# A change to a kernel

A Trainium2 kernel in raw Bass for eight cores. Each change is traced through the code before it is run; then its result is given, and at the end why.

## The inputs

From the reference program:

~~~python
D_MODEL = 1024
BATCH = 8
SEQ = 2048
DEPTH = 1
DEC_BATCH = 16
DEC_SEQ = 16
PAST_LEN = 4096
CHUNK = 64
WINDOW = 128
WIN_CHUNKS = WINDOW // CHUNK
N_HEADS = 16
N_KV_HEADS = 4
HEAD_DIM = 64
GROUP_REP = N_HEADS // N_KV_HEADS
ATTN_WIDTH = N_HEADS * HEAD_DIM
KV_WIDTH = N_KV_HEADS * HEAD_DIM
POOL_WINDOWS = (2, 4, 8, 16)
N_POOL_GROUPS = len(POOL_WINDOWS)
POOL_WIDTH = D_MODEL
POOL_GROUP = POOL_WIDTH // N_POOL_GROUPS
POOL_HIST = max(POOL_WINDOWS) - 1
N_BUCKETS = 32
MAX_DISTANCE = 128
EPS = 1e-6
NEG_INF = -1e30
SPLIT_SIZES = (ATTN_WIDTH, KV_WIDTH, KV_WIDTH, ATTN_WIDTH, POOL_WIDTH, POOL_WIDTH, D_MODEL, D_MODEL)
IN_WIDTH = sum(SPLIT_SIZES)
def setup_inputs(seed: int = 0) -> dict:
    key = jax.random.key(seed)
    ks = jax.random.split(key, 16)
    def nrm(k, shape, scale):
        return jax.random.normal(k, shape, jnp.float32) * scale
    return {
        "x_prompt": nrm(ks[0], (BATCH, SEQ, D_MODEL), 1.0),
        "x_sample": nrm(ks[1], (DEC_BATCH, DEC_SEQ, D_MODEL), 1.0),
        "state_attn_k": nrm(ks[2], (DEPTH, DEC_BATCH, WINDOW, N_KV_HEADS, HEAD_DIM), 1.0),
        "state_attn_v": nrm(ks[3], (DEPTH, DEC_BATCH, WINDOW, N_KV_HEADS, HEAD_DIM), 1.0),
        "state_pool": nrm(ks[4], (DEPTH, DEC_BATCH, POOL_HIST, POOL_WIDTH), 1.0),
        "norm_gain": 1.0 + nrm(ks[5], (DEPTH, D_MODEL), 0.1),
        "w_in": nrm(ks[6], (DEPTH, D_MODEL, IN_WIDTH), D_MODEL ** -0.5),
        "q_norm_gain": 1.0 + nrm(ks[7], (DEPTH, HEAD_DIM), 0.1),
        "k_norm_gain": 1.0 + nrm(ks[8], (DEPTH, HEAD_DIM), 0.1),
        "attn_sinks": nrm(ks[9], (DEPTH, N_HEADS), 1.0),
        "rel_bias": nrm(ks[10], (N_BUCKETS, N_HEADS), 0.5),
        "pool_w": nrm(ks[11], (DEPTH, N_POOL_GROUPS, POOL_GROUP, POOL_GROUP), POOL_GROUP ** -0.5),
        "pool_scale": 1.0 + nrm(ks[12], (DEPTH, POOL_WIDTH), 0.1),
        "w_attn_br": nrm(ks[13], (DEPTH, ATTN_WIDTH, D_MODEL), ATTN_WIDTH ** -0.5),
        "w_pool_br": nrm(ks[14], (DEPTH, POOL_WIDTH, D_MODEL), POOL_WIDTH ** -0.5),
        "w_out": nrm(ks[15], (DEPTH, D_MODEL, D_MODEL), D_MODEL ** -0.5),
    }
~~~

## The kernel

This version passes the check below. Parts that the changes do not touch are left out, as marked.

~~~python
from contextlib import ExitStack
import math
import numpy as np
import concourse.bass as bass
import concourse.mybir as mybir
from concourse.bass_utils import run_bass_kernel_spmd
F32 = mybir.dt.float32
BF16 = mybir.dt.bfloat16
ALU = mybir.AluOpType
AF = mybir.ActivationFunctionType
NCORES = 8
SEQ = 2048
D = 1024
NT = SEQ // 128
NTOK = SEQ + 32
# ... lines 16 to 35 stand in the diff
    return slice(t * 128, min((t + 1) * 128, NTOK))
class Banks:
# ... lines 38 to 40 left out
    def rot(self, lo, n):
        self.i += 1
        return self.use(lo + self.i % n)
    def use(self, b):
        self.n[b] += 1
        return (b, self.n[b])
def plan():
    bk = Banks()
# ... lines 49 to 73 stand in the diff
    for c in range(NCH):
        nxt = NEW_TILES[c + 1] if c + 1 < NCH else []
        old = NEW_TILES[c][3:] if c == 0 else NEW_TILES[c]
        for n, (typ, i) in enumerate([("k", 0), ("k", 1), ("q", 0), ("q", 1), ("q", 2), ("q", 3)]):
            unit(typ, i, c)
            for t in nxt[n:n + 1]:
                step("xa", t)
            for t in old[n:n + 1]:
                values(t)
            if n >= 2:
# ... lines 84 to 130 stand in the diff
        if t == 0 and kt == 0:
            return
        bs = []
        for _ in range(2):
# ... lines 135 to 166 stand in the diff
def build_program():
    nc = bass.Bass("TRN2", target_bir_lowering=False, dynamic_dma_scratch_size=2048)
    def din(name, shape):
        return nc.dram_tensor(name, shape, F32, kind="ExternalInput").ap()
    def dout(name, shape):
        return nc.dram_tensor(name, shape, F32, kind="ExternalOutput").ap()
    x = din("x", [NTOK, D])
    xT = din("xT", [10, 128, 4 * CH])
    wts = din("wts", [NBLK, 128, 1024])
# ... lines 176 to 185 left out
    yT = dout("yT", [10, 128, 4 * CH])
# ... lines 187 to 191 left out
    po = dout("po", [128, 8, 3, 15])
    scr = nc.dram_tensor("scr", [16, 128 * 384], F32, kind="Internal").ap()
    steps = plan()
    with ExitStack() as es:
        def sb(name, shape, dt):
            return es.enter_context(nc.sbuf_tensor(name, shape, dt))
        def sem(name):
            return es.enter_context(nc.semaphore(name))
        hT = sb("hT", [128, 8, NTOK], BF16)
        qm = sb("qm", [128, 8, NTOK], BF16)
# ... lines 202 to 207 stand in the diff
        invc = sb("invc", [128, 8, 16], F32)
        esink = sb("esink", [128, 8], F32)
        st = sb("st", [128, NT + 1, 4], F32)
        pout = sb("pout", [128, 8, 3, 15], F32)
# ... lines 212 to 219 stand in the diff
            o = off[0]
            off[0] += n_f32
            return arena[:, o:o + n_f32]
        kT = carve(2080).bitcast(BF16).rearrange("p (b n) -> p b n", b=2)
        vv = carve(2304).bitcast(BF16).rearrange("p (t c) -> p t c", t=18)
        E = carve(2048).bitcast(BF16).rearrange("p (a h q) -> p a h q", a=2, h=16)
        kTst = carve(256).bitcast(BF16).rearrange("p (s b k) -> p s b k", s=2, b=2)
# ... lines 227 to 242 stand in the diff
        hp = gaf[:, 0:2048].bitcast(BF16).rearrange("p (i c) -> p i c", i=4)
        junk = gaf[:, 2048:2560].bitcast(BF16)
# ... lines 245 to 254 left out
        pb = [es.enter_context(nc.psum_tensor("pb%d" % i, [128, 512], F32)) for i in range(8)]
        filled = [sem("filled%d" % i) for i in range(8)]
# ... lines 257 to 264 stand in the diff
        inv_in = sem("inv_in")
        cm_in = sem("cm_in")
        ones_done = sem("ones_done")
        gain_done = sem("gain_done")
        esink_done = sem("esink_done")
        stat = sem("stat")
        hp_done = sem("hp_done")
# ... lines 272 to 278 left out
        e_exp = sem("e_exp")
        e_done = sem("e_done")
        st_in = sem("st_in")
        hist_sem = sem("hist_sem")
        o_state = sem("o_state")
        pt_full = sem("pt_full")
        rd_done = sem("rd_done")
        o_done = sem("o_done")
        ain = sem("ain")
        halo = sem("halo")
        sums = sem("sums")
        pu_mix = sem("pu_mix")
        po_done = sem("po_done")
        po_sent = sem("po_sent")
        mTd = sem("mTd")
        block = es.enter_context(nc.Block())
        at = {}
        for kind, a, banks, blocks in steps:
            at[(kind,) + a] = banks
        def full(key, i=-1):
            b, u = at[key][i]
            return filled[b], u
# ... lines 301 to 317 stand in the diff
                n_score[a] = len(owner)
                owner += [a[0:3], a[0:3]]
        def ring_block(blk):
# ... lines 321 to 323 left out
        def key_tile(t, sq, kb, kt, hf):
# ... lines 325 to 329 left out
            if kt == 0:
                return kTst[h, sq, kb, :], vst[:, sq, g], 128
            return kT[h, kb, SEQ + 16 * sq:SEQ + 16 * sq + 16], vv[0:16, NT + sq, g], 16
        NX = NT + 1
# ... lines 334 to 339 stand in the diff
                x_load(e, t)
            e.dma_start(out=pars[:, :], in_=par).then_inc(par_in, 16)
# ... lines 342 to 345 left out
            e.dma_start(out=invc[:, :, :], in_=cINV.rearrange("p (a b) -> p a b", a=8)).then_inc(inv_in, 16)
            for kind, a, banks, blocks in steps:
# ... lines 348 to 352 left out
                elif kind == "toeplitz":
# ... lines 354 to 364 left out
                    e.dma_start(out=kn, in_=kf).then_inc(kv_sent, 16)
                    e.wait_ge(vo_done, 3)
# ... lines 367 to 434 stand in the diff
                        if c < NCH - 1:
# ... lines 436 to 449 stand in the diff
                        e.wait_ge(sums, ns)
                        e.tensor_tensor(out=A[:, :, 8:L], in0=B[:, :, 8:L], in1=B[:, :, 4:L - 4], op=ALU.add).then_inc(sums, 1)
                        ns += 1
                    if w >= 16:
                        e.wait_ge(sums, ns)
                        e.tensor_tensor(out=B[:, :, 16:L], in0=A[:, :, 16:L], in1=A[:, :, 8:L - 8], op=ALU.add).then_inc(sums, 1)
                        ns += 1
                    if c == 0:
                        F = A if g in (0, 2) else B
# ... lines 459 to 474 stand in the diff
            e.dma_start(out=g_row, in_=ng).then_inc(gain_in, 16)
            for kind, a, banks, blocks in steps:
                if kind == "gain":
                    for i in range(2):
                        b, u = banks[i]
                        e.wait_ge(filled[b], u)
                        e.activation(out=gain_bc[:, i * 512:(i + 1) * 512], in_=pb[b][:, :], func=AF.Copy).then_inc(emptied[b], 1)
# ... lines 482 to 503 left out
                elif kind == "qb":
# ... lines 505 to 507 left out
                    if i > 4:
                        e.wait_ge(*gone(("qa",) + units[i - 5]))
                    e.activation(out=rst[:, i % 4, :], in_=pb[b][:, 0:CH], func=AF.Ln, bias=EPS).then_inc(emptied[b], 1)
                    e.wait_ge(emptied[b], u)
                    e.activation(out=rst[:, i % 4, :], in_=rst[:, i % 4, :], func=AF.Exp, scale=-0.5).then_inc(rs_done, 1)
                elif kind == "gate":
# ... lines 514 to 520 stand in the diff
                    dst = (ga if typ == "ag" else gp)[:, i, cols(c)]
                    e.activation(out=dst, in_=pb[b][:, 0:CH], func=AF.Silu).then_inc(emptied[b], 1)
                elif kind == "bias":
                    for i, (ab, hh) in enumerate(((0, 0), (0, 1), (1, 0), (1, 1))):
                        e.wait_ge(toe, 16 * 4)
                        e.activation(out=E[:, ab, hh * 8:(hh + 1) * 8, :].rearrange("p h q -> p (h q)"), in_=est[:, i, :], func=AF.Exp).then_inc(e_exp, 1)
                elif kind == "sc":
                    t, sq, kb, kt = a
                    q0, nq = item_shape(t, sq)
                    for hf in range(2):
                        b, u = banks[hf]
# ... lines 532 to 540 stand in the diff
                    b, u = banks[1]
                    n_n += 1
                    e.wait_ge(filled[b], u)
# ... lines 544 to 551 left out
                    ins.then_inc(emptied[b], 1)
                    e.wait_ge(emptied[b], u)
                    e.activation(out=ds[:, 0:4 * nq], in_=ds[:, 0:4 * nq], func=AF.Exp, scale=-1.0).then_inc(rd_done, 1)
                elif kind == "pu":
# ... lines 556 to 564 stand in the diff
                    Uj = U[:, it % 3, j, :]
                    if c < NCH - 1:
                        e.activation(out=Uj[:, 16:16 + CH], in_=pb[b][:, 0:CH], func=AF.Copy).then_inc(emptied[b], 1)
# ... lines 568 to 592 stand in the diff
            for kind, a, banks, blocks in steps:
                if kind == "xa":
# ... lines 595 to 609 left out
                elif kind == "v":
                    t, sq = a
# ... lines 612 to 618 left out
                elif kind == "qb":
                    typ, i, c = a
# ... lines 621 to 628 left out
                    dst = kT[:, i, cols(c)] if typ == "k" else qm[:, i, cols(c)]
# ... lines 630 to 635 left out
                elif kind == "sc":
                    t, sq, kb, kt = a
                    q0, nq = item_shape(t, sq)
                    for hf in range(2):
                        b, u = banks[hf]
                        n = n_score[a] + hf
                        nk = key_tile(t, sq, kb, kt, hf)[2]
                        g = 2 * kb + hf
                        e.wait_ge(emptied[b], u)
# ... lines 645 to 651 stand in the diff
                    q0, nq = item_shape(t, sq)
                    b, u = banks[0]
# ... lines 654 to 656 left out
                    e.tensor_tensor(out=ds, in0=pb[b][:, 0:4 * nq], in1=ds, op=ALU.mult).then_inc(emptied[b], 1)
                    e.wait_ge(emptied[b], u)
                    if n_n == 1:
# ... lines 660 to 669 stand in the diff
                    n = CH if c < NCH - 1 else 384
                    ins = e.scalar_tensor_tensor(out=mixed[:, it % 2, :, 0:n], in0=F[:, :, 16:16 + n], scalar=1.0 / w, in1=U[:, it % 3, :, 16:16 + n], op0=ALU.mult, op1=ALU.subtract)
                    if c == NCH - 1:
# ... lines 673 to 676 left out
                    ins.then_inc(pu_mix, 1)
                elif kind == "pool":
                    it, g, c = a
                    for ob in range(2):
                        b, u = banks[ob]
                        blk = 2 * g + ob
# ... lines 683 to 688 stand in the diff
                        b, u = banks[w]
                        e.wait_ge(filled[b], u)
                        e.wait_ge(*gone(("gm", jb, c), w))
                        if n_m >= 2:
                            e.wait_ge(mTd, n_m - 1)
                        e.scalar_tensor_tensor(out=tt[:, n_m % 2, w, :], in0=th[:, n_m % 2, w, :], scalar=1.0, in1=pb[b][:, 0:CH], op0=ALU.add, op1=ALU.mult).then_inc(emptied[b], 1)
                    n_m += 1
# ... lines 696 to 705 stand in the diff
            ready = set()
            def weights(blocks):
                for blk in blocks:
                    if blk not in ready:
                        ready.add(blk)
                        e.wait_ge(w_in[number[blk] % RING], 16 * (number[blk] // RING + 1))
            def project(bank, blk, src, c):
                wb = ring_block(blk)
                b, u = bank
                if u > 1:
                    e.wait_ge(emptied[b], u - 1)
                for kc in range(8):
                    ins = e.matmul(pb[b][:, 0:CH], lhsT=wb[:, kc, :], rhs=src[:, kc, cols(c)], start=(kc == 0), stop=(kc == 7))
                ins.then_inc(filled[b], 1)
            n_q = 0
            for kind, a, banks, blocks in steps:
# ... lines 722 to 733 left out
                elif kind == "xb":
# ... lines 735 to 744 left out
                    ins.then_inc(filled[b], 1)
                elif kind == "qa":
                    typ, i, c = a
                    weights(blocks)
# ... lines 749 to 755 stand in the diff
                    e.wait_ge(sq_done, n_q)
                    if u > 1:
                        e.wait_ge(emptied[b], u - 1)
                    e.matmul(pb[b][:, 0:CH], lhsT=bd_bf, rhs=sqr[:, n_q % 4, :], start=True, stop=True).then_inc(filled[b], 1)
                elif kind == "v":
                    t, sq = a
# ... lines 762 to 764 left out
                    weights(blocks)
                    if t < 3:
                        e.wait_ge(*gone(("xb", t)))
# ... lines 768 to 780 stand in the diff
                    if t == 0 and kb == 0:
                        e.wait_ge(*gone(("qa",) + units[-1]))
                        e.wait_ge(*gone(("v", NT, 1)))
                    if t == NT:
                        e.wait_ge(st_in, 32)
                    for hf in range(2):
                        b, u = banks[hf]
                        kk, v_, nk = key_tile(t, sq, kb, kt, hf)
# ... lines 789 to 792 left out
                elif kind == "pv":
                    t, sq, kb = a
                    q0, nq = item_shape(t, sq)
# ... lines 796 to 802 left out
                    for kt in kts:
                        n = n_score[a + (kt,)]
                        e.wait_ge(pt_full, n + 1)
                        first, last = kt == kts[0], kt == kts[-1]
                        for hf in range(2):
                            kk, v_, nk = key_tile(t, sq, kb, kt, hf)
                            ins = e.matmul(pb[bo][hf * 64:(hf + 1) * 64, 0:W], lhsT=v_, rhs=pt[0:nk, (n + hf) % 8, 0:W], start=first, stop=last)
                        if last:
                            ins.then_inc(filled[bo], 1)
                        for hf in range(2):
                            nk = key_tile(t, sq, kb, kt, hf)[2]
                            ins = e.matmul(pb[bd][hf * 64:(hf + 1) * 64, 0:W], lhsT=ones_bf[0:nk, :], rhs=pt[0:nk, (n + hf) % 8, 0:W], start=first, stop=last)
                        if last:
                            ins.then_inc(filled[bd], 1)
# ... lines 817 to 834 stand in the diff
                    for w in range(2):
                        project(banks[w], blocks[w], hT, c)
# ... lines 837 to 845 stand in the diff
                    c, jb = a
# ... lines 847 to 853 stand in the diff
    nb = 16
# ... lines 855 to 870 left out
def _lay_weights(win, wa, wp, wo, pw):
    def cut(w, cs):
        return w[:, cs].reshape(8, 128, 128).transpose(1, 0, 2).reshape(128, 1024)
# ... lines 874 to 880 stand in the diff
        elif typ == "q":
            out[i] = cut(win, C_Q + _heads(j))
        elif typ == "ag":
# ... lines 884 to 908 left out
    for blk in range(8):
# ... lines 910 to 955 left out
~~~

## The check

Each version is built for the chip and then run in the instruction-level simulator with its race detector on. The run must end, and the outputs must be finite and agree with the reference within bounds. A version can fail by a data race, a semaphore race, a deadlock, NaN or inf, wrong values, a read of memory that it has not written, or a refusal by the build. The simulator fills memory that was never written with NaN and refuses most reads of bytes that still belong to an earlier tile.

## Change 1, to the kernel above

~~~diff
--- before.py
+++ after.py
@@ -16,20 +16,16 @@
 NCH = 5
 CH = NTOK // NCH
 EPS = 1e-6
-RING = 12
+RING = 9
 XS = 8
-GORDER = (3, 0, 2, 1)
+GORDER = (3, 2, 1, 0)
+NG_GATES = 3
+EARLY = 2
+EARLY_TILES = (EARLY * CH + 127) // 128
 NEW_TILES = [[t for t in range(NT + 1) if (c * CH + 127) // 128 <= t < (c * CH + CH + 127) // 128] for c in range(NCH)]
-BLOCKS = [("v", 0), ("v", 1), ("k", 0), ("k", 1)] + [("q", i) for i in range(8)]
-BLOCKS += [("ag", i) for i in range(8)] + [("pg", i) for i in range(8)]
-for n_, g_ in enumerate(GORDER):
-    BLOCKS += [("pu", 2 * g_), ("pu", 2 * g_ + 1)]
-    if n_ == 0:
-        BLOCKS += [("pw", 0), ("pw", 1)]
-for i_ in range(8):
-    BLOCKS += [("ma", i_), ("mp", i_), ("wa", i_), ("wp", i_)]
-BLOCKS += [("wo", i) for i in range(8)]
-NBLK = len(BLOCKS)
+STORED = [(typ, i) for typ, n in (("k", 2), ("v", 2), ("q", 8), ("ag", 8), ("pu", 8), ("pg", 8), ("ma", 8), ("mp", 8),
+                                  ("wa", 8), ("wp", 8), ("wo", 8), ("pw", 2)) for i in range(n)]
+NBLK = len(STORED)
 def cols(c):
     return slice(c * CH, (c + 1) * CH)
 def tile_cols(t):
@@ -49,25 +45,28 @@
     out = []
     def step(kind, *a, banks=(), blocks=()):
         out.append((kind, a, list(banks), list(blocks)))
-    nq = [0]
     waiting = []
+    nt = [0]
     def unit(typ, i, c):
-        step("qa", typ, i, c, banks=[bk.rot(0, 4)], blocks=[(typ, i)])
+        step("qa", typ, i, c, banks=[bk.rot(0, 5)], blocks=[(typ, i, 0)])
         flush()
         waiting.append((typ, i, c))
     def flush():
         while waiting:
-            nq[0] += 1
-            step("qb", *waiting.pop(), banks=[bk.use(4 + nq[0] % 2)])
+            step("qb", *waiting.pop(), banks=[bk.use(5)])
+    def turn():
+        nt[0] += 1
+        return bk.use(6 + nt[0] % 2)
     def xb(t):
-        step("xb", t, banks=[bk.use(6 + t % 2)])
+        step("xb", t, banks=[turn()])
     def values(t):
         for sq in range(1 if t < NT else 2):
-            step("v", t, sq, banks=[bk.rot(0, 4)], blocks=[("v", 0), ("v", 1)])
-    step("gain", banks=[bk.use(4), bk.use(5)])
+            step("v", t, sq, banks=[turn()], blocks=[("v", 0, 0), ("v", 1, 0)])
+    step("gain", banks=[bk.use(0), bk.use(1)])
+    step("xa", 0)
     for t in NEW_TILES[0]:
-        step("xa", t)
-    for t in NEW_TILES[0]:
+        if t < 3:
+            step("xa", t + 1)
         xb(t)
         if t < 3:
             values(t)
@@ -84,47 +83,84 @@
                 for t in nxt[n - 2:n - 1]:
                     xb(t)
         if c == 0:
-            step("setup", banks=[bk.rot(0, 4)])
+            step("setup", banks=[bk.use(5)])
     step("toeplitz")
     for i in range(4, 8):
         for c in range(NCH):
             unit("q", i, c)
     flush()
-    for typ in ("ag", "pg"):
-        for i in range(8):
-            for c in range(NCH):
-                step("gate", typ, i, c, banks=[bk.rot(0, 4)], blocks=[(typ, i)])
+    def gate(typ, i, c):
+        step("gate", typ, i, c, banks=[bk.rot(0, 8)], blocks=[(typ, i, 0)])
+    for i in range(8):
+        for c in range(NCH):
+            gate("pg", i, c)
+    def pool_parts(lo, n):
+        its = [(lo + k, GORDER[(lo + k) // NCH], (lo + k) % NCH) for k in range(n)]
+        for k in range(n + 2):
+            if k < n:
+                for j in range(2):
+                    yield "pu", its[k] + (j,)
+            if 0 < k <= n:
+                yield "mix", its[k - 1]
+            if k < n:
+                yield "pre", its[k]
+            if k > 1:
+                yield "pool", its[k - 2]
+    def pool_step(kind, a, banks):
+        if kind == "pu":
+            it, g, c, j = a
+            step("pu", it, g, j, c, banks=[banks()], blocks=[("pu", 2 * g + j, 0)])
+        elif kind == "pool":
+            step("pool", *a, banks=[banks(), banks()])
+        else:
+            step(kind, *a)
+        return kind in ("pu", "pool")
+    gates = [("ag", i, c) for i in range(8) for c in range(NCH)]
+    n_pool = NG_GATES * NCH * 3
+    n_taken = 0
+    for kind, a in pool_parts(0, NG_GATES * NCH):
+        if pool_step(kind, a, lambda: bk.rot(0, 8)):
+            n_taken += 1
+            while gates and (40 - len(gates)) * n_pool < n_taken * 40:
+                gate(*gates.pop(0))
+    for g in gates:
+        gate(*g)
     step("bias")
     items = [(t, 0, kb) for t in range(NT) for kb in range(2)]
     for n in range(4):
-        items.insert(12 + 5 * n, (NT, n // 2, n % 2))
-    dense = []
-    its = [(n * NCH + c, g, c) for n, g in enumerate(GORDER) for c in range(NCH)]
-    for n in range(len(its) + 2):
-        if n < len(its):
-            dense += [("pu", 0) + its[n], ("pu", 1) + its[n]]
-        if 0 < n <= len(its):
-            dense.append(("mix",) + its[n - 1])
-        if n > 1:
-            dense.append(("pool",) + its[n - 2])
-    n_dense = len([d for d in dense if d[0] != "mix"])
-    taken = [0, 0]
-    def fill(upto):
-        while taken[0] < upto and taken[1] < len(dense):
-            d = dense[taken[1]]
-            taken[1] += 1
-            if d[0] == "mix":
-                step("mix", *d[1:])
-                continue
-            taken[0] += 1
-            if d[0] == "pu":
-                j, it, g, c = d[1:]
-                step("pu", it, g, j, c, banks=[bk.rot(5, 3)], blocks=[("pu", 2 * g + j)])
-                if j == 1:
-                    step("pre", it, g, c)
-            else:
-                it, g, c = d[1:]
-                step("pool", it, g, c, banks=[bk.rot(5, 3), bk.rot(5, 3)], blocks=[("pw", g // 2)])
+        items.insert(2 * EARLY_TILES + 2 + 5 * n, (NT, n // 2, n % 2))
+    n_first = 2 * EARLY_TILES
+    def dense_bank():
+        return bk.rot(5, 3)
+    def early_parts():
+        for jb in range(8):
+            for c in range(EARLY):
+                for w in range(2):
+                    yield "gm1", (jb, c, w)
+            yield "th", (jb,)
+            for c in range(EARLY):
+                for w in range(2):
+                    yield "br1", (jb, c, w)
+        for jb in range(8):
+            for c in range(EARLY):
+                yield "fin", (c, jb)
+    def early_step(kind, a):
+        if kind == "gm1":
+            step("gm1", *a, banks=[dense_bank()], blocks=[(("ma", "mp")[a[2]], a[0], 0)])
+        elif kind == "br1":
+            step("br1", *a, banks=[dense_bank()], blocks=[(("wa", "wp")[a[2]], a[0], 0)])
+        elif kind == "fin":
+            step("fin", *a, banks=[dense_bank()], blocks=[("wo", a[1], 0)])
+        else:
+            step(kind, *a)
+        return kind != "th"
+    first = list(pool_parts(NG_GATES * NCH, (4 - NG_GATES) * NCH))
+    later = list(early_parts())
+    n_one, n_two = sum(k in ("pu", "pool") for k, a in first), sum(k != "th" for k, a in later)
+    taken = [0]
+    def fill(upto, parts, do):
+        while parts and taken[0] < upto:
+            taken[0] += do(*parts.pop(0))
     ns = [0]
     def scores(item, kt):
         t = item[0]
@@ -135,32 +171,41 @@
             ns[0] += 1
             bs.append(bk.use(ns[0] % 3))
         step("sc", *item, kt, banks=bs)
+    def fill_at(x):
+        if x <= 2 * n_first:
+            fill(n_one * x / (2 * n_first), first, lambda k, a: pool_step(k, a, dense_bank))
+        else:
+            fill(n_one + n_two * (x - 2 * n_first) / (2 * (len(items) - n_first)), later, early_step)
     scores(items[0], 0)
     scores(items[0], 1)
     for n, item in enumerate(items):
+        if n == n_first:
+            fill(n_one + 1, first, lambda k, a: pool_step(k, a, dense_bank))
+            step("early")
+            taken[0] = n_one
         if n + 1 < len(items):
             scores(items[n + 1], 0)
-        fill(n_dense * (2 * n + 1) / (2 * len(items)))
+        fill_at(2 * n + 1)
         if n + 1 < len(items):
             scores(items[n + 1], 1)
         od = [bk.use(3), bk.use(4)]
         step("pv", *item, banks=od)
         step("norm", *item, banks=od)
-        fill(n_dense * (2 * n + 2) / (2 * len(items)))
-    fill(n_dense + 1)
+        fill_at(2 * n + 2)
+    fill(n_one + n_two + 1, later, early_step)
     step("residual")
     def merge(jb, c):
-        step("gm", jb, c, banks=[bk.rot(0, 8), bk.rot(0, 8)], blocks=[("ma", jb), ("mp", jb)])
-        step("br", jb, c, banks=[bk.rot(0, 8), bk.rot(0, 8)], blocks=[("wa", jb), ("wp", jb)])
+        step("gm", jb, c, banks=[bk.rot(0, 8), bk.rot(0, 8)], blocks=[("ma", jb, 1), ("mp", jb, 1)])
+        step("br", jb, c, banks=[bk.rot(0, 8), bk.rot(0, 8)], blocks=[("wa", jb, 1), ("wp", jb, 1)])
     def final(c):
         for jb in range(8):
-            step("fin", c, jb, banks=[bk.rot(0, 8)], blocks=[("wo", jb)])
+            step("fin", c, jb, banks=[bk.rot(0, 8)], blocks=[("wo", jb, 1)])
     for jb in range(7):
-        for c in range(NCH):
+        for c in range(EARLY, NCH):
             merge(jb, c)
-    for c in range(NCH):
+    for c in range(EARLY, NCH):
         merge(7, c)
-        if c:
+        if c > EARLY:
             final(c - 1)
     final(NCH - 1)
     return out
@@ -202,6 +247,7 @@
         ga = sb("ga", [128, 8, NTOK], BF16)
         gp = sb("gp", [128, 8, NTOK], BF16)
         ring = sb("ring", [128, RING, 1024], BF16)
+        pw_sb = sb("pw_sb", [128, 2, 1024], BF16)
         cm = sb("cm", [128, 256], BF16)
         ones_bf = sb("ones_bf", [128, 64], BF16)
         pars = sb("pars", [128, 18], F32)
@@ -212,8 +258,8 @@
         ident, bd_bf = cm[:, 0:128], cm[:, 128:256]
         qgcol, kgcol, sink_t, psc8 = pars[:, 0:1], pars[:, 1:2], pars[:, 2:10], pars[:, 10:18]
         mT = qm
-        AT = 2080 + 2304 + 2048 + 256 + 256 + 256 + 2048 + 768 + 1024 + 832
-        PL = 3 * 928 + 2 * 928
+        AT = 2080 + 2304 + 2048 + 256 + 256 + 256 + 2048 + 1024 + 1024
+        PL = 832 + 3 * 928 + 2 * 928
         arena = sb("arena", [128, AT + PL], F32)
         off = [0]
         def carve(n_f32):
@@ -227,16 +273,18 @@
         vst = carve(256).bitcast(BF16).rearrange("p (s c) -> p s c", s=2)
         hist = carve(256).rearrange("p (b s x) -> p b s x", b=8, s=2)
         pt = carve(2048).bitcast(BF16).rearrange("p (i c) -> p i c", i=8)
-        praw = carve(768).bitcast(BF16).rearrange("p (i c) -> p i c", i=3)
+        praw = carve(1024).bitcast(BF16).rearrange("p (i c) -> p i c", i=4)
         dsb = carve(1024).rearrange("p (i c) -> p i c", i=2)
         mixed = carve(832).bitcast(BF16).rearrange("p (i j c) -> p i j c", i=2, j=2)
         U = carve(2784).rearrange("p (i j c) -> p i j c", i=3, j=2)
         A_, B_ = (carve(928).rearrange("p (j c) -> p j c", j=2) for _ in range(2))
-        est = arena[:, AT:AT + 4096].rearrange("p (i c) -> p i c", i=4)
-        xr = arena[:, 0:8 * 4 * CH].rearrange("p (i j c) -> p i j c", i=8, j=4)
-        mo = 8 * 4 * CH
+        est = arena[:, AT - 4096:AT].rearrange("p (i c) -> p i c", i=4)
+        th1 = arena[:, AT:AT + 1664].bitcast(BF16).rearrange("p (i w c) -> p i w c", i=2, w=4)
+        tt = arena[:, AT + 1664:AT + 3328].rearrange("p (i w c) -> p i w c", i=2, w=2)
+        xr1 = arena[:, AT + 3328:AT + 3328 + 5 * CH].rearrange("p (i c) -> p i c", i=5)
+        xr = arena[:, 0:6 * 4 * CH].rearrange("p (i j c) -> p i j c", i=6, j=4)
+        mo = 6 * 4 * CH
         th = arena[:, mo:mo + 2 * CH].bitcast(BF16).rearrange("p (i w c) -> p i w c", i=2, w=2)
-        tt = arena[:, mo + 2 * CH:mo + 6 * CH].rearrange("p (i w c) -> p i w c", i=2, w=2)
         gpf = gp[:, :, :].rearrange("p b n -> p (b n)").bitcast(F32)
         gaf = ga[:, :, :].rearrange("p b n -> p (b n)").bitcast(F32)
         xbuf = gpf[:, 0:XS * 1024].rearrange("p (i c) -> p i c", i=XS)
@@ -257,8 +305,13 @@
         emptied = [sem("emptied%d" % i) for i in range(8)]
         w_in = [sem("w_in%d" % i) for i in range(RING)]
         x_in = [sem("x_in%d" % i) for i in range(XS)]
-        xr_in = [sem("xr_in%d" % i) for i in range(8)]
-        y_sent = [sem("y_sent%d" % i) for i in range(3)]
+        xr_in = [sem("xr_in%d" % i) for i in range(6)]
+        y_sent = sem("y_sent")
+        xr1_in = [sem("xr1_in%d" % i) for i in range(5)]
+        y1_sent = [sem("y1_sent%d" % i) for i in range(5)]
+        pw_in = sem("pw_in")
+        add1 = sem("add1")
+        tail_in = sem("tail_in")
         par_in = sem("par_in")
         gain_in = sem("gain_in")
         rb_in = sem("rb_in")
@@ -301,17 +354,26 @@
         def gone(key, i=-1):
             b, u = at[key][i]
             return emptied[b], u
-        number = {blk: i for i, blk in enumerate(BLOCKS)}
-        final_step = {}
+        order, final_step = [], {}
         for si, (kind, a, banks, blocks) in enumerate(steps):
             for blk in blocks:
+                if blk not in final_step:
+                    order.append(blk)
                 final_step[blk] = si
+        number = {blk: i for i, blk in enumerate(order)}
         loads_at = {}
-        for i in range(RING, NBLK):
-            loads_at.setdefault(final_step[BLOCKS[i - RING]] + 1, []).append(i)
+        for i in range(RING, len(order)):
+            loads_at.setdefault(final_step[order[i - RING]] + 1, []).append(i)
         units = [a for kind, a, banks, blocks in steps if kind == "qb"]
         items = [a for kind, a, banks, blocks in steps if kind == "pv"]
-        merges = [a for kind, a, banks, blocks in steps if kind == "br"]
+        merges = [a[0:2] for kind, a, banks, blocks in steps if kind == "br" or (kind == "br1" and a[2] == 1)]
+        early_fins = [a for kind, a, banks, blocks in steps if kind == "fin" and a[0] < EARLY]
+        last_pool = [("pool",) + a for kind, a, banks, blocks in steps if kind == "pool"][-1]
+        sums_at, n_sums = {}, 0
+        for kind, a, banks, blocks in steps:
+            if kind == "pre":
+                n_sums += a[1] + (a[2] == 0)
+                sums_at[a] = n_sums
         n_score, owner = {}, [None]
         for kind, a, banks, blocks in steps:
             if kind == "sc":
@@ -334,6 +396,9 @@
         def x_load(e, t):
             n = 128 if t < NT else 32
             e.dma_start(out=xbuf[0:n, t % XS, :], in_=x[t * 128:t * 128 + n, :]).then_inc(x_in[t % XS], 16)
+        def residual(e, n):
+            c, jb = early_fins[n]
+            e.dma_start(out=xr1[:, n % 5, :], in_=xT[2 * c + jb // 4, :, (jb % 4) * CH:(jb % 4 + 1) * CH]).then_inc(xr1_in[n % 5], 16)
         @block.sync
         def _(e):
             for t in range(4):
@@ -367,68 +432,78 @@
                     e.dma_start(out=pv, in_=vo[:, 0, :]).then_inc(kv_sent, 16)
                     for bq in range(2):
                         e.dma_start(out=svn[bq], in_=vo[0:16, 1 + bq, :]).then_inc(kv_sent, 16)
+                elif kind == "early":
+                    e.wait_ge(pu_mix, 20)
+                    e.wait_ge(halo, 20)
+                    e.wait_ge(po_done, 8)
+                    e.wait_ge(*full(last_pool))
+                    e.dma_start(out=po, in_=pout[:, :, :, :]).then_inc(po_sent, 16)
+                    for n in range(5):
+                        residual(e, n)
                 elif kind == "residual":
-                    e.wait_ge(po_done, 8)
-                    e.dma_start(out=po, in_=pout[:, :, :, :]).then_inc(po_sent, 16)
                     e.wait_ge(*full(("pv",) + items[-1]))
                     e.wait_ge(ain, len(items))
-                    e.wait_ge(pu_mix, 20)
-                    e.wait_ge(*full(("pool", 19, GORDER[-1], NCH - 1)))
-                    for i in range(8):
-                        e.dma_start(out=xr[:, i, :, :].rearrange("p j c -> p (j c)"), in_=xT[i]).then_inc(xr_in[i], 16)
+                    for i in range(6):
+                        e.dma_start(out=xr[:, i, :, :].rearrange("p j c -> p (j c)"), in_=xT[4 + i]).then_inc(xr_in[i], 16)
                 elif kind == "fin":
                     c, jb = a
                     i = 2 * c + jb // 4
+                    dst = yT[i, :, (jb % 4) * CH:(jb % 4 + 1) * CH]
                     e.wait_ge(*gone(("fin", c, jb)))
-                    e.dma_start(out=yT[i, :, (jb % 4) * CH:(jb % 4 + 1) * CH], in_=xr[:, i % 8, jb % 4, :]).then_inc(y_sent[min(i, 2)], 16)
-            e.wait_ge(y_sent[0], 16 * 4)
-            e.wait_ge(y_sent[1], 16 * 4)
-            e.wait_ge(y_sent[2], 16 * 32)
+                    if c < EARLY:
+                        n = early_fins.index(a)
+                        e.dma_start(out=dst, in_=xr1[:, n % 5, :]).then_inc(y1_sent[n % 5], 16)
+                        if n and n + 4 < len(early_fins):
+                            e.wait_ge(y1_sent[(n - 1) % 5], 16 * ((n - 1) // 5 + 1))
+                            residual(e, n + 4)
+                    else:
+                        e.dma_start(out=dst, in_=xr[:, i - 4, jb % 4, :]).then_inc(y_sent, 16)
+            for i in range(5):
+                e.wait_ge(y1_sent[i], 16 * len(early_fins[i::5]))
+            e.wait_ge(y_sent, 16 * 24)
             e.wait_ge(kv_sent, 16 * 4)
             e.wait_ge(po_sent, 16)
             e.wait_ge(o_state, 16 * 4)
         @block.gpsimd
         def _(e):
             def load(i):
-                e.dma_start(out=ring[:, i % RING, :], in_=wts[i]).then_inc(w_in[i % RING], 16)
+                typ, j, _ = order[i]
+                e.dma_start(out=ring[:, i % RING, :], in_=wts[STORED.index((typ, j))]).then_inc(w_in[i % RING], 16)
             e.dma_start(out=cm[:, :], in_=cM).then_inc(cm_in, 16)
             e.memset(ones_f, 1.0).then_inc(ones_done, 1)
             e.memset(ones_bf[:, :], 1.0).then_inc(ones_done, 1)
+            e.memset(U[:, 0, :, 0:16], 0.0).then_inc(halo, 1)
             for i in range(4):
                 load(i)
             e.wait_ge(x_in[3], 16)
-            for i in range(4, 8):
+            for i in range(4, RING):
                 load(i)
-            e.wait_ge(x_in[6], 16)
-            for i in range(8, RING):
-                load(i)
+            for j in range(2):
+                e.dma_start(out=pw_sb[:, j, :], in_=wts[STORED.index(("pw", j))]).then_inc(pw_in, 16)
             e.dma_start(out=kTst, in_=skT).then_inc(st_in, 16)
             e.dma_start(out=vst, in_=sv.rearrange("s t c -> t s c")).then_inc(st_in, 16)
             ns = 0
             n_m = 0
             for si, (kind, a, banks, blocks) in enumerate(steps):
                 for i in loads_at.get(si, ()):
-                    prev = steps[final_step[BLOCKS[i - RING]]]
+                    prev = steps[final_step[order[i - RING]]]
                     e.wait_ge(*full((prev[0],) + prev[1]))
                     load(i)
-                if kind == "bias":
-                    e.wait_ge(e_exp, 4)
-                    e.wait_ge(inv_in, 16)
-                    e.wait_ge(hist_sem, 16)
-                    e.memset(U[:, 0, :, 0:16], 0.0).then_inc(halo, 1)
-                elif kind == "pre":
+                if kind == "pre":
                     it, g, c = a
                     w, b0 = 2 << g, 2 * g
                     L = 432 if c < NCH - 1 else 464
-                    Ui = U[:, it % 3, :, :]
+                    Ui, A, B = U[:, it % 3, :, :], A_, B_
+                    if it == 0:
+                        e.wait_ge(inv_in, 16)
+                        e.wait_ge(hist_sem, 16)
                     e.wait_ge(*gone(("pu", it, g, 0, c)))
                     e.wait_ge(*gone(("pu", it, g, 1, c)))
                     if c == NCH - 1:
-                        e.tensor_copy(out=Ui[:, :, 400:464].rearrange("p j (s x) -> p j s x", s=2)[:, :, :, 0:16], in_=hist[:, b0:b0 + 2, :, :]).then_inc(sums, 1)
-                        ns += 1
+                        e.tensor_copy(out=Ui[:, :, 400:464].rearrange("p j (s x) -> p j s x", s=2)[:, :, :, 0:16], in_=hist[:, b0:b0 + 2, :, :]).then_inc(tail_in, 1)
+                        e.wait_ge(tail_in, it // NCH + 1)
                         e.tensor_copy(out=pout[:, b0:b0 + 2, 0, :], in_=Ui[:, :, 385:400]).then_inc(po_done, 1)
                         e.tensor_copy(out=pout[:, b0:b0 + 2, 1:3, :], in_=Ui[:, :, 400:464].rearrange("p j (s x) -> p j s x", s=2)[:, :, :, 17:32]).then_inc(po_done, 1)
-                        e.wait_ge(sums, ns)
                     if it < 19:
                         if it >= 2:
                             e.wait_ge(pu_mix, it - 1)
@@ -436,14 +511,8 @@
                             e.tensor_copy(out=U[:, (it + 1) % 3, :, 0:16], in_=Ui[:, :, 416:432]).then_inc(halo, 1)
                         else:
                             e.memset(U[:, (it + 1) % 3, :, 0:16], 0.0).then_inc(halo, 1)
-                    if it:
-                        e.wait_ge(pu_mix, it)
-                    e.wait_ge(halo, it + 1)
-                    A, B = A_, B_
-                    e.tensor_tensor(out=A[:, :, 2:L], in0=Ui[:, :, 2:L], in1=Ui[:, :, 1:L - 1], op=ALU.add).then_inc(sums, 1)
-                    ns += 1
+                    e.wait_ge(add1, it + 1)
                     if w >= 4:
-                        e.wait_ge(sums, ns)
                         e.tensor_tensor(out=B[:, :, 4:L], in0=A[:, :, 4:L], in1=A[:, :, 2:L - 2], op=ALU.add).then_inc(sums, 1)
                         ns += 1
                     if w >= 8:
@@ -459,16 +528,16 @@
                         e.wait_ge(sums, ns)
                         e.tensor_tensor(out=F[:, :, 16:32], in0=F[:, :, 16:32], in1=invc[:, b0:b0 + 2, :], op=ALU.mult).then_inc(sums, 1)
                         ns += 1
+                elif kind == "br1" and a[2] == 1:
+                    jb, c, _ = a
+                    e.wait_ge(*gone(("br1",) + a))
+                    e.tensor_tensor(out=mT[:, jb, cols(c)], in0=tt[:, n_m % 2, 0, :], in1=tt[:, n_m % 2, 1, :], op=ALU.add).then_inc(mTd, 1)
+                    n_m += 1
                 elif kind == "br":
                     jb, c = a
                     e.wait_ge(*gone(("br", jb, c)))
                     e.tensor_tensor(out=mT[:, jb, cols(c)], in0=tt[:, n_m % 2, 0, :], in1=tt[:, n_m % 2, 1, :], op=ALU.add).then_inc(mTd, 1)
                     n_m += 1
-        sums_at, n_sums = {}, 0
-        for kind, a, banks, blocks in steps:
-            if kind == "pre":
-                n_sums += a[1] + 1 + (a[2] == NCH - 1) + (a[2] == 0)
-                sums_at[a] = n_sums
         @block.scalar
         def _(e):
             n_q = n_n = n_m = 0
@@ -514,7 +583,8 @@
                     typ, i, c = a
                     b, u = banks[0]
                     e.wait_ge(filled[b], u)
-                    if typ == "ag" and i == 0 and c == 0:
+                    if i == 0 and c == 0:
+                        e.wait_ge(hp_done, NX)
                         e.wait_ge(*gone(("qa",) + units[-1]))
                         e.wait_ge(kv_sent, 16 * 4)
                         e.wait_ge(s_sent, 16)
@@ -532,9 +602,11 @@
                         n = n_score[a] + hf
                         nk = key_tile(t, sq, kb, kt, hf)[2]
                         e.wait_ge(filled[b], u)
-                        if n > 3:
-                            e.wait_ge(pt_full, n - 3)
-                        e.activation(out=praw[0:nk, n % 3, 0:4 * nq], in_=pb[b][0:nk, 0:4 * nq], func=AF.Exp, scale=0.125).then_inc(emptied[b], 1)
+                        if n > 4:
+                            e.wait_ge(pt_full, n - 4)
+                        elif n == 1:
+                            e.wait_ge(e_exp, 4)
+                        e.activation(out=praw[0:nk, n % 4, 0:4 * nq], in_=pb[b][0:nk, 0:4 * nq], func=AF.Exp, scale=0.125).then_inc(emptied[b], 1)
                 elif kind == "norm":
                     t, sq, kb = a
                     q0, nq = item_shape(t, sq)
@@ -556,9 +628,7 @@
                     it, g, j, c = a
                     b, u = banks[0]
                     e.wait_ge(filled[b], u)
-                    if it < 3:
-                        e.wait_ge(e_exp, 4)
-                    else:
+                    if it >= 3:
                         e.wait_ge(pu_mix, it - 2)
                         e.wait_ge(halo, it - 1)
                         e.wait_ge(po_done, 2 * ((it - 3 + 1) // NCH))
@@ -568,25 +638,31 @@
                     else:
                         e.activation(out=Uj[:, 16:400], in_=pb[b][:, 0:384], func=AF.Copy)
                         e.activation(out=Uj[:, 400:464].rearrange("p (s x) -> p s x", s=2)[:, :, 16:32], in_=pb[b][:, 384:416].rearrange("p (s x) -> p s x", s=2), func=AF.Copy).then_inc(emptied[b], 1)
+                elif kind == "th":
+                    jb, = a
+                    if jb == 0:
+                        e.wait_ge(pu_mix, 20)
+                        e.wait_ge(po_done, 8)
+                        e.wait_ge(halo, 20)
+                        e.wait_ge(*full(last_pool))
+                    elif jb >= 2:
+                        e.wait_ge(*gone(("br1", jb - 2, EARLY - 1, 1)))
+                    for c in range(EARLY):
+                        for w in range(2):
+                            b, u = at[("gm1", jb, c, w)][0]
+                            e.wait_ge(filled[b], u)
+                            e.activation(out=th1[:, jb % 2, 2 * c + w, :], in_=pb[b][:, 0:CH], func=AF.Tanh, scale=0.5).then_inc(emptied[b], 1)
                 elif kind == "gm":
                     jb, c = a
                     if n_m == 0:
-                        e.wait_ge(pu_mix, 20)
-                        e.wait_ge(po_done, 8)
-                        e.wait_ge(halo, 20)
+                        e.wait_ge(ain, len(items))
                     for w in range(2):
                         b, u = banks[w]
                         e.wait_ge(filled[b], u)
                         if n_m >= 2:
-                            e.wait_ge(*gone(("br",) + merges[n_m - 2], w))
+                            e.wait_ge(*gone(("br",) + merges[2 * 8 + n_m - 2], w))
                         e.activation(out=th[:, n_m % 2, w, :], in_=pb[b][:, 0:CH], func=AF.Tanh, scale=0.5).then_inc(emptied[b], 1)
                     n_m += 1
-                elif kind == "fin":
-                    c, jb = a
-                    if c == 2 and jb == 7:
-                        for i in range(2):
-                            e.wait_ge(y_sent[i], 16 * 4)
-                            e.dma_start(out=xr[:, i, :, :].rearrange("p j c -> p (j c)"), in_=xT[8 + i]).then_inc(xr_in[i], 16)
         @block.vector
         def _(e):
             n_n = n_m = n_vo = 0
@@ -645,7 +721,7 @@
                         if n > 8:
                             e.wait_ge(*full(("pv",) + owner[n - 8]))
                         e.tensor_tensor(out=pt[0:nk, n % 8, 0:4 * nq].rearrange("p (r q) -> p r q", r=4),
-                                        in0=praw[0:nk, n % 3, 0:4 * nq].rearrange("p (r q) -> p r q", r=4),
+                                        in0=praw[0:nk, n % 4, 0:4 * nq].rearrange("p (r q) -> p r q", r=4),
                                         in1=E[0:nk, kt, g * 4:(g + 1) * 4, 0:nq], op=ALU.mult).then_inc(pt_full, 1)
                 elif kind == "norm":
                     t, sq, kb = a
@@ -660,10 +736,23 @@
                         e.wait_ge(*gone(("gate", "ag", 7, NCH - 1)))
                     gs = ga[:, kb * 4:(kb + 1) * 4, q0:q0 + nq]
                     e.tensor_tensor(out=gs, in0=ds.rearrange("p (r q) -> p r q", r=4), in1=gs, op=ALU.mult).then_inc(ain, 1)
+                elif kind == "pre":
+                    it, g, c = a
+                    L = 432 if c < NCH - 1 else 464
+                    Ui = U[:, it % 3, :, :]
+                    e.wait_ge(*gone(("pu", it, g, 0, c)))
+                    e.wait_ge(*gone(("pu", it, g, 1, c)))
+                    e.wait_ge(halo, it + 1)
+                    if c == NCH - 1:
+                        e.wait_ge(tail_in, it // NCH + 1)
+                    if it:
+                        e.wait_ge(pu_mix, it)
+                    e.tensor_tensor(out=A_[:, :, 2:L], in0=Ui[:, :, 2:L], in1=Ui[:, :, 1:L - 1], op=ALU.add).then_inc(add1, 1)
                 elif kind == "mix":
                     it, g, c = a
                     w = 2 << g
                     F = A_ if g in (0, 2) else B_
+                    e.wait_ge(add1, it + 1)
                     e.wait_ge(sums, sums_at[a])
                     if it >= 2:
                         e.wait_ge(*full(("pool", it - 2, GORDER[(it - 2) // NCH], (it - 2) % NCH)))
@@ -683,6 +772,19 @@
                         e.wait_ge(filled[b], u)
                         gs = gp[:, blk, cols(c)]
                         e.scalar_tensor_tensor(out=gs, in0=pb[b][:, 0:CH], scalar=psc8[:, blk:blk + 1], in1=gs, op0=ALU.mult, op1=ALU.mult).then_inc(emptied[b], 1)
+                elif kind == "br1":
+                    jb, c, w = a
+                    b, u = banks[0]
+                    if n_m == 0 and w == 0:
+                        e.wait_ge(halo, 20)
+                        e.wait_ge(po_done, 8)
+                        e.wait_ge(*full(last_pool))
+                    e.wait_ge(filled[b], u)
+                    e.wait_ge(*gone(("gm1", jb, c, w)))
+                    if n_m >= 2:
+                        e.wait_ge(mTd, n_m - 1)
+                    e.scalar_tensor_tensor(out=tt[:, n_m % 2, w, :], in0=th1[:, jb % 2, 2 * c + w, :], scalar=1.0, in1=pb[b][:, 0:CH], op0=ALU.add, op1=ALU.mult).then_inc(emptied[b], 1)
+                    n_m += w
                 elif kind == "br":
                     jb, c = a
                     for w in range(2):
@@ -696,10 +798,15 @@
                 elif kind == "fin":
                     c, jb = a
                     b, u = banks[0]
-                    i = 2 * c + jb // 4
                     e.wait_ge(filled[b], u)
-                    e.wait_ge(xr_in[i % 8], 16 * (i // 8 + 1))
-                    xs_ = xr[:, i % 8, jb % 4, :]
+                    if c < EARLY:
+                        n = early_fins.index(a)
+                        e.wait_ge(xr1_in[n % 5], 16 * (n // 5 + 1))
+                        xs_ = xr1[:, n % 5, :]
+                    else:
+                        i = 2 * (c - EARLY) + jb // 4
+                        e.wait_ge(xr_in[i], 16)
+                        xs_ = xr[:, i, jb % 4, :]
                     e.scalar_tensor_tensor(out=xs_, in0=pb[b][:, 0:CH], scalar=0.5, in1=xs_, op0=ALU.mult, op1=ALU.add).then_inc(emptied[b], 1)
         @block.tensor
         def _(e):
@@ -749,7 +856,7 @@
                     if typ == "k" and i == 0:
                         for t in NEW_TILES[c][-2:]:
                             e.wait_ge(*gone(("xb", t)))
-                    project(banks[0], (typ, i), hT, c)
+                    project(banks[0], blocks[0], hT, c)
                 elif kind == "qb":
                     b, u = banks[0]
                     n_q += 1
@@ -768,13 +875,13 @@
                     if u > 1:
                         e.wait_ge(emptied[b], u - 1)
                     for kc in range(8):
-                        wv = ring[:, number[("v", kc // 4)] % RING, (kc % 4) * 256:(kc % 4 + 1) * 256]
+                        wv = ring[:, number[("v", kc // 4, 0)] % RING, (kc % 4) * 256:(kc % 4 + 1) * 256]
                         ins = e.matmul(pb[b][0:n, 0:256], lhsT=hT[:, kc, t0:t0 + n], rhs=wv, start=(kc == 0), stop=(kc == 7))
                     ins.then_inc(filled[b], 1)
                 elif kind == "gate":
                     typ, i, c = a
                     weights(blocks)
-                    project(banks[0], (typ, i), hT, c)
+                    project(banks[0], blocks[0], hT, c)
                 elif kind == "sc":
                     t, sq, kb, kt = a
                     q0, nq = item_shape(t, sq)
@@ -817,18 +924,31 @@
                 elif kind == "pu":
                     it, g, j, c = a
                     weights(blocks)
-                    project(banks[0], ("pu", 2 * g + j), hT, c)
+                    project(banks[0], blocks[0], hT, c)
                 elif kind == "pool":
                     it, g, c = a
-                    weights([("pw", 0), ("pw", 1)])
+                    if it == 0:
+                        e.wait_ge(pw_in, 32)
                     e.wait_ge(pu_mix, it + 1)
-                    wb = ring[:, number[("pw", g // 2)] % RING, :].rearrange("p (g k c) -> p g k c", g=2, k=2)
+                    wb = pw_sb[:, g // 2, :].rearrange("p (g k c) -> p g k c", g=2, k=2)
                     for ob in range(2):
                         b, u = banks[ob]
-                        e.wait_ge(emptied[b], u - 1)
+                        if u > 1:
+                            e.wait_ge(emptied[b], u - 1)
                         for kc in range(2):
                             ins = e.matmul(pb[b][:, 0:CH], lhsT=wb[:, g % 2, kc, ob * 128:(ob + 1) * 128], rhs=mixed[:, it % 2, kc, :], start=(kc == 0), stop=(kc == 1))
                         ins.then_inc(filled[b], 1)
+                elif kind == "gm1":
+                    jb, c, w = a
+                    weights(blocks)
+                    project(banks[0], blocks[0], hT, c)
+                elif kind == "br1":
+                    jb, c, w = a
+                    weights(blocks)
+                    if jb == 0 and c == 0 and w == 0:
+                        e.wait_ge(ain, 2 * EARLY_TILES)
+                        e.wait_ge(*gone(last_pool))
+                    project(banks[0], blocks[0], (ga, gp)[w], c)
                 elif kind == "gm":
                     jb, c = a
                     weights(blocks)
@@ -837,9 +957,8 @@
                 elif kind == "br":
                     jb, c = a
                     weights(blocks)
-                    if jb == 0 and c == 0:
+                    if jb == 0 and c == EARLY:
                         e.wait_ge(ain, len(items))
-                        e.wait_ge(*gone(("pool", 19, GORDER[-1], NCH - 1)))
                     project(banks[0], blocks[0], ga, c)
                     project(banks[1], blocks[1], gp, c)
                 elif kind == "fin":
@@ -847,7 +966,7 @@
                     weights(blocks)
                     if jb == 0:
                         e.wait_ge(mTd, merges.index((7, c)) + 1)
-                    project(banks[0], ("wo", jb), mT, c)
+                    project(banks[0], blocks[0], mT, c)
     return nc
 def _bucket_onehot():
     rel = (127 - np.arange(384)).astype(np.int32)
@@ -874,7 +993,7 @@
     rows = np.concatenate([_heads(j) for j in range(8)])
     start = {"k": C_K, "pu": C_PU, "pg": C_PG, "ma": C_MA, "mp": C_MP}
     out = np.empty((NBLK, 128, 1024), np.float32)
-    for i, (typ, j) in enumerate(BLOCKS):
+    for i, (typ, j) in enumerate(STORED):
         nat = np.arange(128) + 128 * j
         if typ in start:
             out[i] = cut(win, start[typ] + nat)
~~~

### Trace

1. The hunks, in order.
 - Constants: RING 12→9, GORDER reversed, EARLY=2, EARLY_TILES=7 (959//128). Weight storage becomes `STORED`, and blocks gain a pass index.
 - plan(): new bank assignments. "pg" gates run first. Three pool groups run beside the "ag" gates. The fourth group fills the first 14 attention items, then an early merge of chunks 0 and 1 (gm1, th, br1, fin) fills the rest.
 - Memory: pw_sb, th1 and xr1 are new. mixed moves past AT, praw gets 4 slots, est, th and tt are re-placed, and xr shrinks to 6 slots.
 - Semaphores: xr1_in, y1_sent, pw_in, add1 and tail_in.
 - Engines: the first window add moves from GpSimd to Vector. Scalar gains "th", Vector and GpSimd gain "br1", Tensor gains gm1 and br1, and sync gains "early".

2. Arena sizes. The carves through dsb total 2080+2304+2048+256·3+2048+1024+1024 = 11296 = AT. mixed lies at AT, U at AT+832, and A_ and B_ at AT+3616 to AT+5472, which equals PL. est is AT−4096 to AT, exactly pt, praw and dsb. th1 takes AT to +1664, tt to +3328, and xr1 to +5408. xr ends at 9984 and th at 10816. All fit.

3. Does est now collide with attention scratch? Scalar waits `e.wait_ge(e_exp, 4)` at n == 1, the first score (owner starts with one entry). Vector writes pt only after Scalar has emptied that score bank. Because est no longer lies over U, the early `e.memset(U[:, 0, :, 0:16], 0.0)` needs no e_exp wait. The est overlap closes here.

4. Does "pg" first overwrite xbuf, which lives in gp? The gate now waits `hp_done, NX` plus the older kv_sent, s_sent and last-qa waits. It runs for pg at i=0, c=0, before any ag on the same engine. The lines that place vo and kn are left out.

5. Pool chain. For it=0, GpSimd gives halo 1 by memset. Vector waits halo 1 and adds into A_, giving add1=1. GpSimd for g=3 makes three sums plus one for c=0, so sums=4. `sums_at` adds a[1] + (c==0) = 4, which agrees.
 - At it=4, `tail_in` becomes 1. Vector waits for 4//5+1 = 1, and GpSimd increments it before it waits on add1, so there is no cycle.
 - The last iteration (it=19, g=0, c=4) adds no sums, and its mix still waits add1=20.
 - Vector's write of A_ waits `pu_mix, it`, which covers the earlier readers, since each mix also waited for all sums.

6. mT = qm. Early merges write columns 0 to 831. Scores still to come read columns 896 upward. br1 waits `ain, 2 * EARLY_TILES` = 14, and the decode items are inserted from index 16, so the first 14 items are tiles 0 to 6. This overlap is ordered.

7. Early phase, banks. `dense_bank()` is bk.rot(5, 3): three banks, cycled by consecutive calls. `early_parts` yields four gm1 parts for a jb (two chunks, two w) and then "th". Only Scalar's "th" empties gm1 banks. So the fourth gm1 takes the bank of the first, and `project` waits `emptied[b], u - 1`, which th must supply. Does th stand in Scalar's stream ahead of anything that needs Tensor to move past that fourth gm1?

8. Counting the fill. n_two = 32 + 32 + 16 = 80; there are 36 items and n_first = 14, so each call raises the limit by 80/44 = 1.818.
 - Item n=14, x=29: the limit is n_one+1.818, so gm1 parts 1 and 2 are emitted.
 - x=30: the limit is n_one+3.636, so gm1 parts 3 and 4 are emitted. taken is now n_one+4, and `while parts and taken[0] < upto` stops. "th" is still in the list.
 - Item n=15 begins with `scores(items[16], 0)`, an "sc" step. Only then does x=31 pop th.

9. The step order is therefore gm1(0,0,0), gm1(0,0,1), sc(item 15, kt 1), pv, norm, gm1(0,1,0), gm1(0,1,1), sc(item 16, kt 0), th(0).
 - Tensor walks this list in order. At gm1(0,1,1) it waits for the emptied count of gm1(0,0,0)'s bank. The rotor moves only on rot calls, so the three intervening advances bring it to the same bank; sc and pv call `use`, which leaves the rotor alone.
 - Scalar walks the same list. After norm of item 14 it meets sc(item 16, kt 0) and executes `e.wait_ge(filled[b], u)`. That fill comes from Tensor's sc step, which lies after gm1(0,1,1).
 - Scalar's th, the only source of the missing increment, lies behind that sc.
 Tensor waits on Scalar and Scalar on Tensor.

10. Could another event break the cycle? emptied of banks 5 to 7 is raised once per use by that use's consumer. The pool uses before it are already counted in u−1, and no other instruction increments for gm1(0,0,0). The Trainium skill lets Tensor pull only LDWEIGHTS ahead of matmuls, so the later score matmuls cannot pass the waiting projection. The cycle does not depend on timing.

11. Ring of 9 at the end. The last blocks in `order` are ma7, mp7, wa7, wp7, wo0 to wo7. wo5 stands nine places after ma7, so its load is placed after ma7's final step, gm(7,4), and waits for it. But plan() emits merge(7,2), merge(7,3), final(2), merge(7,4). fin(2,5) needs wo5 before gm(7,4) can issue on Tensor. With 12 slots, 4+8 blocks fitted; with 9 this is a second cycle, reached only if the first were absent.

12. Remaining places. xr1 is loaded after pu_mix 20, halo 20, po_done 8 and the last pool matmul, so U, A_ and B_ have no readers left. Its slots are reloaded only after y1_sent for the same slot. residual waits for the last pv and for all ain. pw_in is waited at its full 32.

13. Ranking. No earlier race or bad value was found in the printed lines. The first certain fault is the gm1/th cycle at attention item 15, on every schedule. The ring cycle stands behind it. The run is expected to stop in deadlock: Tensor at the fourth gm1, Scalar at the score of item 16.

Verdict before the run: it deadlocks (chance of passing: 2 in 100).

### Result

The version deadlocked.

~~~text
DeadlockException: Deadlock detected!
simulate(): machine quiescent with 5 timeline(s) still parked — deadlock:
  Core 0: ACT waits for PE, PE waits for ACT.
  Core 0: ACT is stuck at I-1871 (EventSemaphore, just before kernel.py:609): filled1 (Sem101) is 48 and must be >= 49. PE I-6528 (Matmult, kernel.py:898) would add 1, but comes 11 instructions after I-6517, where PE is stuck; 41 more instructions would add to it.
  Core 0: PE is stuck at I-6517 (EventSemaphore, just before kernel.py:825): emptied6 (Sem114) is 41 and must be >= 42. ACT I-1882 (Activation, kernel.py:654) would add 1, but comes 11 instructions after I-1871, where ACT is stuck; 41 more instructions would add to it.
  Core 0: DVE is stuck at I-3227 (EventSemaphore, just before kernel.py:723): emptied1 (Sem109) is 48 and must be >= 49. ACT I-1873 (Activation, kernel.py:609) would add 1, but comes 2 instructions after I-1871, where ACT is stuck; 41 more instructions would add to it.
  Core 0: PL is stuck at I-484 (EventSemaphore, just before kernel.py:471): filled6 (Sem106) is 42 and must be >= 43. PE I-6525 (Matmult, kernel.py:825) would add 1, but comes 8 instructions after I-6517, where PE is stuck; 40 more instructions would add to it.
  Core 0: SP is stuck at I-104 (EventSemaphore, just before kernel.py:455): emptied7 (Sem115) is 42 and must be >= 64. ACT I-1884 (Activation, kernel.py:654) would add 1, but comes 13 instructions after I-1871, where ACT is stuck; 41 more instructions would add to it.
~~~

## Trying a fix

Step 9 found it: PE's wait on emptied6 for 42 is the fourth gm1, ACT's wait on filled1 for 49 the score before th. The repair must emit th directly behind that gm1. Step 11's ring cycle needs all merges of jb 7 before final(2).

~~~diff
--- before.py
+++ after.py
@@ -160,5 +160,5 @@
     taken = [0]
     def fill(upto, parts, do):
-        while parts and taken[0] < upto:
+        while parts and (taken[0] < upto or parts[0][0] == "th"):
             taken[0] += do(*parts.pop(0))
     ns = [0]
@@ -206,7 +206,6 @@
     for c in range(EARLY, NCH):
         merge(7, c)
-        if c > EARLY:
-            final(c - 1)
-    final(NCH - 1)
+    for c in range(EARLY, NCH):
+        final(c)
     return out
 def build_program():
~~~

Every th now follows its fourth gm1 with no score between, so Scalar reaches it from fills already issued. With gm(7,4) and br(7,4) before any late fin, the loads of wo5 to wo7 into nine slots wait only for earlier steps. No buffer or semaphore total changes; waits by merges.index still match. The remaining risk is a race in the early or late merge, neither of which the stopped run finished. Chance of passing: 84 in 100.

The patched version passed the check.

The run confirms that both hunks together suffice; neither was tested alone, and the patched version was not run on a chip. The first hunk cures the printed cycle. The second gives up the placing of final(2) between merge(7,3) and merge(7,4); final(3) already stood after merge(7,4). "needs all merges of jb 7 before final(2)" is too strong, since with nine slots the ring needs only gm(7,4) before fin(2,5) and br(7,4) before fin(2,7). "must emit th directly behind that gm1" is too strong as well: one Tanh step behind each gm1 would also free the banks in time. The forecast's race did not appear in the simulator.

## Why change 1 failed

The deciding rule is in the code: each engine runs its own steps in list order, so a grouped consumer that alone frees a rotating bank must be listed before any step that holds its engine for later work of the waiting producer. A chip would hang too: the Trainium skill has ScalarE strictly FIFO and lets TensorE pull ahead only LDWEIGHTS, so neither side can pass its wait.

Before the change every dense part that took a bank had its consumer in the same step, so a fill could stop anywhere.

The ring has a like rule, from `loads_at`: a block's first use must come after the last use of the block nine places ahead of it.

The trace in hindsight. The verdict was right. Steps 8 and 9 decided it: the limits recount correctly, and the order that they give matches the printed cycle. The result agrees with step 10, which found no other releaser. Step 4 rested partly on left-out lines. Step 1 is wrong to call GORDER reversed: it goes from (3, 0, 2, 1) to the descending (3, 2, 1, 0), which does not touch the cause.

The second cycle, of step 11, follows from the code. The failing run stopped before it, and the patched version finishes every merge before `final(c)`, so no run showed it.

To carry over. When producers rotate through fewer PSUM banks than they fill before one grouped consumer, check that, between the first producer that must wait for a bank and that consumer, the step plan puts no step that holds the consumer's engine for later work of the waiting engine. When a weight ring shrinks, check that no step needs a block whose load waits for a later step.
